# A change to a kernel

A Trainium2 kernel in Tile. Each change is traced through the code before it is run; then its result is given, and at the end why.

## The inputs

From the reference program:

~~~python
D_MODEL = 1024
BATCH = 1
SEQ = 512
DEPTH = 1
RET_HEADS = 4
RET_DK = 128
RET_DV = 256
RET_CHUNK = 128
ROPE_BASE = 10000.0
ATT_PATTERNS = ((128, 1), (512, 4), (2048, 16))
ATT_GROUPS = 3
ATT_HEADS_PER_GROUP = 4
ATT_HEADS = ATT_GROUPS * ATT_HEADS_PER_GROUP
ATT_DH = 128
ATT_QBLOCK = 128
REL_BUCKETS = 32
REL_MAX_EXACT = REL_BUCKETS // 2
REL_MAX_DIST = 2048
N_EXPERTS = 32
TOP_K = 4
D_EXPERT = D_MODEL
SWIGLU_LIMIT = 7.0
SWIGLU_ALPHA = 1.702
MOE_BLOCK = 128
EPS = 1e-6
GN_EPS = 1e-5
RET_QK_W = RET_HEADS * RET_DK
RET_V_W = RET_HEADS * RET_DV
ATT_W = ATT_HEADS * ATT_DH
ATT_OUT_W = ATT_HEADS_PER_GROUP * ATT_DH
IN_SPLITS = (RET_QK_W, RET_QK_W, RET_V_W, RET_V_W, ATT_W, ATT_W, ATT_W, D_MODEL, D_MODEL)
IN_W = 9728
kernel_name = "hybrid_retention_dilated_moe_block"
_drawn_inputs = setup_inputs
def setup_inputs(seed: int = 0) -> dict:
    key = jax.random.key(seed)
    ks = jax.random.split(key, 20)
    D, L, E, F = D_MODEL, DEPTH, N_EXPERTS, D_EXPERT
    nrm = jax.random.normal
    f32 = jnp.float32
    return {
        "x": nrm(ks[0], (BATCH, SEQ, D), f32),
        "c": nrm(ks[1], (BATCH, D), f32),
        "w_ada": nrm(ks[2], (L, D, 6 * D), f32) * (0.5 * D ** -0.5),
        "b_ada": nrm(ks[3], (L, 6 * D), f32) * 0.02,
        "g_mix": 1.0 + 0.02 * nrm(ks[4], (L, D), f32),
        "w_in": nrm(ks[5], (L, D, IN_W), f32) * D ** -0.5,
        "rel_bias": nrm(ks[6], (REL_BUCKETS, ATT_HEADS), f32) * 0.2,
        "w_ret_o": nrm(ks[7], (L, RET_V_W, D), f32) * RET_V_W ** -0.5,
        "w_att_o": nrm(ks[8], (L, ATT_OUT_W, D), f32) * ATT_OUT_W ** -0.5,
        "w_o": nrm(ks[9], (L, D, D), f32) * D ** -0.5,
        "g_ffn": 1.0 + 0.02 * nrm(ks[10], (L, D), f32),
        "w_router": nrm(ks[11], (L, D, E), f32) * D ** -0.5,
        "b_router": nrm(ks[12], (L, E), f32) * 0.01,
        "w_mlp1": nrm(ks[13], (L, E, D, 2 * F), f32) * D ** -0.5,
        "b_mlp1": nrm(ks[14], (L, E, 2 * F), f32) * 0.01,
        "w_mlp2": nrm(ks[15], (L, E, F, D), f32) * F ** -0.5,
        "b_mlp2": nrm(ks[16], (L, E, D), f32) * 0.01,
        "g_final": 1.0 + 0.02 * nrm(ks[17], (D,), f32),
    }
def setup_inputs(seed=0):
    import zlib
    import numpy as np
    out = dict(_drawn_inputs(seed))
    spreads = {}
    factors = {'g_mix': 5.731,
     'rel_bias': 5.897,
     'g_ffn': 3.877,
     'b_router': 6.305,
     'b_mlp1': 8.0,
     'b_mlp2': 64.0,
     'g_final': 8.449}
    for name, (base, spread) in spreads.items():
        noise = np.random.default_rng([zlib.crc32(name.encode()), seed]).standard_normal(out[name].shape)
        drawn = base * np.exp(spread * noise) if base else spread * noise
        out[name] = __import__('jax').numpy.asarray(drawn.astype(out[name].dtype))
    for name, factor in factors.items():
        out[name] = (out[name] * factor).astype(out[name].dtype)
    return out
~~~

## The kernel

This version passes the check below. Parts that the changes do not touch are left out, as marked.

~~~python
import math
from contextlib import ExitStack
import numpy as np
import concourse.bass as bass
import concourse.tile as tile
import concourse.bacc as bacc
from concourse import mybir
from concourse.bass import ds
F32 = mybir.dt.float32
F32R = mybir.dt.float32r
BF = mybir.dt.bfloat16
I32 = mybir.dt.int32
U32 = mybir.dt.uint32
AF = mybir.ActivationFunctionType
OP = mybir.AluOpType
AX = mybir.AxisListType
PSUM = bass.MemoryType.PSUM
P = 128
D = 1024
S = 512
KC = 8
NT = 4
E = 32
CAP = 96
F2 = 2048
EPS = 1e-6
GN_EPS = 1e-5
SCALE = 128 ** -0.5
NEG = -1e30
RQ, RK, RV, RG, AQ, AK, AV, GA, GB = 0, 512, 1024, 2048, 3072, 4608, 6144, 7680, 8704
NRA = 3
NRB = 5
NRC = 4
LH = 6
LL = 4
POOL_SET = (3, 11, 19)
ROWS = S + P
def _bucket(dist):
    dist = np.asarray(dist, np.int32)
    ratio = np.log(np.maximum(dist, 1).astype(np.float32) / np.float32(16)) / np.float32(math.log(2048 / 16))
    large = 16 + (ratio * np.float32(16)).astype(np.int32)
    large = np.minimum(large, 31)
    return np.where(dist < 16, dist, large)
def _constants():
    c = {}
    pos = np.arange(S, dtype=np.float32)
    inv = (np.float32(10000.0) ** (-np.arange(64, dtype=np.float32) / np.float32(64))).astype(np.float32)
    ang = (pos[None, :] * inv[:, None]).astype(np.float32)
    cos, sin = np.cos(ang).astype(np.float32), np.sin(ang).astype(np.float32)
    c["k_rope"] = np.stack([np.concatenate([cos, cos]), np.concatenate([sin, -sin])], 1)
    j = np.arange(P)[:, None]
    x = np.arange(S)[None, :]
    dec = []
    for h in range(4):
# ... lines 55 to 58 left out
    def put(base, t, dist, valid):
        if valid:
            oh[int(_bucket(dist)), base + t] = 1.0
        else:
            oh[32, base + t] = 1.0
    for t in range(384):
        d = 255 - t
        put(0, t, max(d, 0), 0 <= d <= 128)
    for t in range(256):
        m = 127 - t
        put(384, t, 4 * max(m, 0), m >= 0)
        put(640, t, 4 * max(m, 0), m >= 0 and m % 4 == 0)
    c["k_bucket"] = oh
    c["k_flip"] = np.ascontiguousarray(np.eye(P, dtype=np.float32)[::-1])
    m = np.zeros((P, 420), np.float32)
    m[:, 0:128] = np.eye(P)
    m[:, 128:256] = (np.arange(P)[:, None] < np.arange(P)[None, :])
    m[:, 256:352] = np.arange(1, 97)[None, :]
    m[:, 352:384] = np.arange(32)[None, :]
    m[:, 384] = np.arange(P)
    m[:, 385] = S + np.arange(P)
    m[:, 386] = -(S + np.arange(P))
    m[:, 387] = np.arange(P) % 32
    m[:64, 388:420] = np.tile(np.eye(32), (2, 1))
    c["k_misc"] = m
    return c
def body(tc, a, out, dbg=None, stop=None):
    nc = tc.nc
    V, A, G, PE, SP = nc.vector, nc.scalar, nc.gpsimd, nc.tensor, nc.sync
    dbg = dbg or {}
    top = ExitStack()
    cp = top.enter_context(tc.tile_pool(name="const", bufs=1))
    wr = top.enter_context(tc.tile_pool(name="wr", bufs=NRA))
    hlx = ExitStack()
    hl = hlx.enter_context(tc.tile_pool(name="hl", bufs=6))
    def dram(ap, off, dims):
        return bass.AP(tensor=ap.tensor, offset=ap.offset + off, ap=dims)
    def bcast(ap, off, n, parts=P):
        return dram(ap, off, [[0, parts], [1, n]])
    misc = cp.tile([P, 420], F32, name="misc")
    SP.dma_start(misc, a["k_misc"])
    ident = misc[:, 0:128]
    ones_r = cp.tile([P, P], F32, name="ones_r")
    G.memset(ones_r, 1.0)
    mhalf = cp.tile([P, 1], F32, name="mhalf")
    G.memset(mhalf, -0.5)
    xn2 = nc.dram_tensor("s_h2", [ROWS, D], F32).ap()
    acc = nc.dram_tensor("s_acc", [ROWS, D], F32).ap()
    x1d = nc.dram_tensor("s_x1", [S, D], F32).ap()
    modr = nc.dram_tensor("s_mod", [1, 4096], F32).ap()
    btab = nc.dram_tensor("s_bias", [4, 896], F32).ap()
    stA = [nc.dram_tensor(f"s_sta{h}", [S, 2], F32).ap() for h in range(4)]
    stB = [nc.dram_tensor(f"s_stb{h}", [S, 2], F32).ap() for h in range(4)]
    wada, win = a["w_ada"], a["w_in"]
    def load_cols(src, ncols, col0, n, t, kc=KC, eng=SP):
        eng.dma_start(t, dram(src, col0, [[ncols, P], [P * ncols, kc], [1, n]]))
    rms_n = [0]
    def rms_cols(ss, n, eps, pool):
        r = pool.tile([P, 2], F32, name="rms")
        V.tensor_scalar(r[:, 0:1], ss, 1.0 / n, eps, op0=OP.mult, op1=OP.add)
        G.tensor_tensor(r[:, 1:2], r[:, 0:1], mhalf, op=OP.pow)
        return r[:, 1:2]
    p1 = ExitStack()
    psA = p1.enter_context(tc.tile_pool(name="psA", bufs=2, space=PSUM))
    attp = p1.enter_context(tc.tile_pool(name="attp", bufs=1, side="right", reuse_waits="tile"))
    ph = p1.enter_context(tc.tile_pool(name="hT", bufs=1, side="right", reuse_waits="tile"))
    hTh = ph.tile([P, KC, S], F32R, name="hTh")
    hTl = ph.tile([P, KC, S], F32R, name="hTl")
    cvec = cp.tile([P, KC], F32, name="cvec")
    SP.dma_start(cvec, a["c"].rearrange("o (k p) -> p (o k)", p=P))
    csig = cp.tile([P, KC], F32, name="csig")
    A.activation(csig, cvec, AF.Sigmoid)
    cs = cp.tile([P, KC], F32, name="cs")
    V.tensor_mul(cs, cvec, csig)
    def ada_acc(w, pool, n):
        ac = pool.tile([P, n], F32, name="ada_acc", bufs=2)
        V.tensor_scalar(ac, w[:, 0, :], cs[:, 0:1], None, op0=OP.mult)
        for kc in range(1, KC):
            V.scalar_tensor_tensor(ac, w[:, kc, :], cs[:, kc:kc + 1], ac, op0=OP.mult, op1=OP.add)
        return ac
    with ExitStack() as s0:
        p0 = s0.enter_context(tc.tile_pool(name="p0", bufs=1, side="right", reuse_waits="tile"))
        xin = p0.tile([P, NT, D], F32, name="xin")
        xv = a["x"].rearrange("o (t p) d -> p (o t) d", p=P)
        for t in range(NT):
            SP.dma_start(xin[:, t], xv[:, t])
        bcol = p0.tile([P, 16], F32, name="bcol")
        G.dma_start(bcol, dram(a["b_ada"], 0, [[1, P], [P, 16]]))
        gcol = p0.tile([P, KC], F32, name="gcol")
        G.dma_start(gcol, dram(a["g_mix"], 0, [[1, P], [P, KC]]))
        pm = psA.tile([P, 512], F32, name="pm", tag="pt")
        for i in range(4):
            w = p0.tile([P, KC, 256], F32, name="w_ada", bufs=5)
            load_cols(wada, 6144, 1024 + 256 * i, 256, w)
            for nb in range(2):
                for kc in range(KC):
                    PE.matmul(pm[:, 2 * i + nb:2 * i + nb + 1], w[:, kc, nb * P:(nb + 1) * P], cs[:, kc:kc + 1],
                              start=(kc == 0), stop=(kc == KC - 1))
            w = p0.tile([P, KC, 256], F32, name="w_ada", bufs=5)
            load_cols(wada, 6144, 256 * i, 256, w)
            ac = ada_acc(w, p0, 256)
            for nb in range(2):
                PE.matmul(pm[:, 16 + 2 * i + nb:17 + 2 * i + nb], ac[:, nb * P:(nb + 1) * P], ones_r[:, 0:1],
                          start=True, stop=True)
        scol = p0.tile([P, KC], F32, name="scol")
        V.scalar_tensor_tensor(scol, pm[:, 0:8], 1.0, bcol[:, 8:16], op0=OP.add, op1=OP.add)
        gm = p0.tile([P, KC], F32, name="gm")
        V.tensor_mul(gm, scol, gcol)
        sh = p0.tile([P, KC], F32, name="sh")
        V.tensor_add(sh, pm[:, 16:24], bcol[:, 0:8])
        ssq = p0.tile([P, NT], F32, name="ssq")
        xn = p0.tile([P, NT, D], F32, name="xn")
        for t in range(NT):
            A.activation(xn[:, t], xin[:, t], AF.Square, accum_out=ssq[:, t:t + 1])
            r = rms_cols(ssq[:, t:t + 1], D, EPS, p0)
            V.tensor_scalar(xn[:, t], xin[:, t], r, None, op0=OP.mult)
        for kc in range(KC):
            pt = psA.tile([P, S], F32, name="pt", tag="pt")
            for t in range(NT):
                PE.transpose(pt[:, t * P:(t + 1) * P], xn[:, t, kc * P:(kc + 1) * P], ident)
            hf = p0.tile([P, S], F32, name="hf", bufs=2)
            V.tensor_scalar(hf, pt, gm[:, kc:kc + 1], sh[:, kc:kc + 1], op0=OP.mult, op1=OP.add)
            A.activation(hTh[:, kc], hf, AF.Copy)
            V.tensor_sub(hTl[:, kc], hf, hTh[:, kc].bitcast(F32))
    def split(w, n=1024):
        hi = hl.tile([P, n], F32R, name="w_hi", tag="hi")
        lo = hl.tile([P, n], F32R, name="w_lo", tag="lo")
        return hi, lo
    queue = []
    ready = {}
    def want(key, src, ncols, col0, kc=KC):
        queue.append((key, src, ncols, col0, kc))
    def fetch(key):
        while key not in ready:
            two = queue[:2]
            del queue[:2]
            t = wr.tile([P, 2, KC, P], F32, name="w_raw", tag="wr")
            for i, (k, src, ncols, col0, kc) in enumerate(two):
                SP.dma_start(t[:, i, :kc], dram(src, col0, [[ncols, P], [P * ncols, kc], [1, P]]))
                ready[k] = t[:, i, :kc]
        return ready.pop(key)
    def unit(key, mh, ml, kc=KC):
        raw = fetch(key)
        hi = hl.tile([P, KC, P], F32R, name="w_hi", tag="hi")
        lo = hl.tile([P, KC, P], F32R, name="w_lo", tag="lo")
        A.activation(hi[:, :kc], raw, AF.Copy)
        V.tensor_sub(lo[:, :kc], raw, hi[:, :kc].bitcast(F32))
        ps = psA.tile([P, S], F32, name="pp", tag="pp")
        for k in range(kc):
            PE.matmul(ps, hi[:, k], mh[:, k], start=(k == 0), stop=False)
            PE.matmul(ps, hi[:, k], ml[:, k], start=False, stop=False)
            PE.matmul(ps, lo[:, k], mh[:, k], start=False, stop=(k == kc - 1))
        return ps
# ... lines 212 to 227 left out
    atH = attp.tile([P, 4, S], F32R, name="atH")
    atL = attp.tile([P, 4, S], F32R, name="atL")
    s1 = ExitStack()
    p1c = s1.enter_context(tc.tile_pool(name="p1c", bufs=1, side="right", reuse_waits="tile"))
    p1w = s1.enter_context(tc.tile_pool(name="p1w", bufs=2, side="right", reuse_waits="tile"))
    bias = p1c.tile([P, 4, 512], F32, name="bias")
    with ExitStack() as sb:
        pb = sb.enter_context(tc.tile_pool(name="pb", bufs=1, side="right", reuse_waits="tile"))
        rel = pb.tile([33, 12], F32, name="rel")
        G.memset(rel, NEG)
        G.dma_start(rel[0:32], a["rel_bias"])
        bk = pb.tile([33, 896], F32, name="bk")
        G.dma_start(bk, a["k_bucket"])
        bv = pb.tile([4, 896], F32, name="bv")
        for g, (c0, n) in enumerate(((0, 384), (384, 256), (640, 256))):
            pv = psA.tile([P, S], F32, name="pv", tag="pt")
            PE.matmul(pv[:4, :n], rel[:, 4 * g:4 * g + 4], bk[:, c0:c0 + n], start=True, stop=True)
            V.tensor_copy(bv[:, c0:c0 + n], pv[:4, :n])
        G.dma_start(btab, bv)
        bf = pb.tile([P, 4, 512], F32, name="bf")
        for c0, n, o in ((0, 256, 0), (384, 128, 256), (640, 128, 384)):
            G.dma_start(bf[:, :, o:o + n], dram(btab, c0, [[1, P], [896, 4], [1, n]]))
        flip = pb.tile([P, P], F32, name="flip")
        G.dma_start(flip, a["k_flip"])
        for h in range(4):
            pv = psA.tile([P, S], F32, name="pv", tag="pt")
            PE.matmul(pv, flip, bf[:, h], start=True, stop=True)
            V.tensor_copy(bias[:, h], pv)
    def p_order(ap):
        return ap.rearrange("p (a t) -> p t a", t=4)
    for h in range(4):
        qT, kT, vv = [], [], []
        for g in range(3):
            ps = unit((AQ, g, h), hTh, hTl)
            q = p1w.tile([P, S], F32, name=f"q{g}")
# ... lines 263 to 267 left out
        for g in range(3):
            ps = unit((AK, g, h), hTh, hTl)
            k = p1w.tile([P, S], F32, name=f"k{g}")
# ... lines 271 to 275 left out
        s = p1w.tile([P, 8, 256], F32, name="s", bufs=1)
        G.memset(s[:, 0, 0:P], NEG)
        for n in range(NT):
            if n % 2 == 0:
                ps = psA.tile([P, 2, 256], F32, name="sc", tag="ps")
# ... lines 281 to 286 left out
        for T in range(NT):
            if T % 2 == 0:
                ps = psA.tile([P, 2, 256], F32, name="sc", tag="ps")
# ... lines 290 to 293 left out
        st = p1w.tile([P, 8, 2], F32, name="st")
        V.tensor_reduce(st[:, :, 0], s, axis=AX.X, op=OP.max, negate=True)
        for i in range(8):
            A.activation(s[:, i], s[:, i], AF.Exp, bias=st[:, i, 0:1], accum_out=st[:, i, 1:2])
        G.dma_start(dram(stA[h], 0, [[2, P], [256, 4], [1, 2]]), st[:, 0:4])
        G.dma_start(dram(stB[h], 0, [[8, P], [2, 4], [1, 2]]), st[:, 4:8])
        so = p1w.tile([P, 8, 2], F32, name="so")
        G.dma_start(so[:, 0:4], dram(stB[h], 0, [[2, P], [256, 4], [1, 2]]))
        G.dma_start(so[:, 4:8], dram(stA[h], 0, [[8, P], [2, 4], [1, 2]]))
        mn = p1w.tile([P, 8], F32, name="mn")
        V.tensor_tensor(mn, st[:, :, 0], so[:, :, 0], op=OP.min)
        ex = p1w.tile([P, 2, 8], F32, name="ex")
# ... lines 306 to 308 left out
        lw = p1w.tile([P, 2, 8], F32, name="lw")
# ... lines 310 to 313 left out
        f = p1w.tile([P, 8], F32, name="f")
        V.tensor_mul(f, ex[:, 0], lw[:, 1])
        for g in range(3):
            ps = unit((AV, g, h), hTh, hTl)
            vT = p1w.tile([P, S], F32, name="vT")
            if g:
                A.activation(vT.rearrange("p (t a) -> p t a", t=4), p_order(ps), AF.Copy)
            else:
                A.activation(vT, ps, AF.Copy)
            pt = psA.tile([P, NT, P], F32, name="pt", tag="pt")
            for t in range(NT):
                PE.transpose(pt[:, t], vT[:, t * P:(t + 1) * P], ident)
            v = p1w.tile([P, NT, P], F32, name=f"v{g}")
            A.activation(v, pt, AF.Copy)
            vv.append(v)
        for i in range(8):
            V.tensor_scalar(s[:, i], s[:, i], f[:, i:i + 1], None, op0=OP.mult)
        blocks = []
        for n in range(NT):
# ... lines 333 to 338 left out
        po = psA.tile([P, S], F32, name="po", tag="po")
        pview = p_order(po)
        for b0 in range(0, len(blocks), 4):
            grp = blocks[b0:b0 + 4]
            pt = psA.tile([P, NT, P], F32, name="pt", tag="pt")
            for i, (si, b, _, _, _) in enumerate(grp):
                PE.transpose(pt[:, i], s[:, si, b * P:(b + 1) * P], ident)
            pT = p1w.tile([P, NT, P], F32, name="pT")
            if (b0 // 4) % 2:
                A.activation(pT[:, :len(grp)], pt[:, :len(grp)], AF.Copy)
            else:
                V.tensor_copy(pT[:, :len(grp)], pt[:, :len(grp)])
            for i, (_, _, v, kind, t) in enumerate(grp):
                o = po[:, t * P:(t + 1) * P] if kind == "n" else pview[:, t]
                k = b0 + i
                PE.matmul(o, v, pT[:, i], start=(k == 0), stop=(k == len(blocks) - 1), skip_group_check=True)
        A.activation(atH[:, h], po, AF.Copy)
        V.tensor_sub(atL[:, h], po, atH[:, h].bitcast(F32))
    s1.close()
# ... lines 358 to 360 left out
    rp = p1.enter_context(tc.tile_pool(name="rp", bufs=1, side="right", reuse_waits="tile"))
    rtH = rp.tile([P, KC, S], F32R, name="rtH")
    rtL = rp.tile([P, KC, S], F32R, name="rtL")
    s2 = ExitStack()
    p2c = s2.enter_context(tc.tile_pool(name="p2c", bufs=1, side="right", reuse_waits="tile"))
    p2w = s2.enter_context(tc.tile_pool(name="p2w", bufs=2, side="right", reuse_waits="tile"))
    rope = p2c.tile([P, 2, S], F32, name="rope")
    G.dma_start(rope, a["k_rope"])
    dec = p2c.tile([P, 4, S], F32, name="dec")
    G.dma_start(dec, a["k_decay"])
    z = wr.tile([P, D], F32, name="z", tag="wr")
# ... lines 372 to 375 left out
    def gates(h, yn):
        for c in range(2):
            ps = unit((RG, h, c), hTh, hTl)
            sg = p2w.tile([P, S], F32, name="sg")
            A.activation(sg, ps, AF.Sigmoid)
            V.tensor_mul(sg, sg, ps)
            pt = psA.tile([P, NT, P], F32, name="pt", tag="pt")
            for t in range(NT):
                PE.transpose(pt[:, t], yn[:, t, c * P:(c + 1) * P], ident)
            V.tensor_mul(sg, sg, pt.rearrange("p a b -> p (a b)"))
            A.activation(rtH[:, 2 * h + c], sg, AF.Copy)
            V.tensor_sub(rtL[:, 2 * h + c], sg, rtH[:, 2 * h + c].bitcast(F32))
    prev = None
    for h in range(4):
        rot = []
        for base in (RQ, RK):
            ps = unit((base, h), hTh, hTl)
            r = p2w.tile([P, S], F32, name=f"r{base}")
            tmp = p2w.tile([P, S], F32, name="rtmp")
# ... lines 395 to 400 left out
        v = p2w.tile([P, NT, 256], F32, name="rv")
        for c in range(2):
            ps = unit((RV, h, c), hTh, hTl)
            vT = p2w.tile([P, S], F32, name="rvT", bufs=1)
            A.activation(vT, ps, AF.Copy)
            pt = psA.tile([P, NT, P], F32, name="pt", tag="pt")
            for t in range(NT):
                PE.transpose(pt[:, t], vT[:, t * P:(t + 1) * P], ident)
            A.activation(v[:, :, c * P:(c + 1) * P], pt, AF.Copy)
        sT = []
        for j in range(NT):
            n = S - j * P
            ps = psA.tile([P, S], F32, name="rs", tag="ps")
            PE.matmul(ps[:, :n], rk[:, j * P:(j + 1) * P], rq[:, j * P:], start=True, stop=True)
            t = p2w.tile([P, n], F32, name=f"sT{j}", bufs=1)
            V.tensor_mul(t, ps[:, :n], dec[:, h, :n])
            sT.append(t)
        yn = p2w.tile([P, NT, 256], F32, name="yn")
        for i in range(NT):
            if i % 2 == 0:
                po = psA.tile([P, 2, 256], F32, name="y", tag="po")
# ... lines 422 to 424 left out
            bs = p2w.tile([P, 6], F32, name="bs")
            V.bn_stats(bs, y)
            mv = p2w.tile([P, 4], F32, name="mv")
            V.bn_aggr(mv[:, 0:2], bs)
            V.tensor_scalar(mv[:, 2:3], mv[:, 1:2], 1.0, GN_EPS, op0=OP.mult, op1=OP.add)
            G.tensor_tensor(mv[:, 3:4], mv[:, 2:3], mhalf, op=OP.pow)
            V.tensor_scalar(yn[:, i], y, mv[:, 0:1], mv[:, 3:4], op0=OP.subtract, op1=OP.mult)
        gates(h, yn)
    s2.close()
# ... lines 434 to 437 left out
    mp = mpx.enter_context(tc.tile_pool(name="mp", bufs=1))
    mw = s3.enter_context(tc.tile_pool(name="mw", bufs=2, side="right", reuse_waits="tile"))
    mgH = mp.tile([P, KC, S], F32R, name="mgH")
    mgL = mp.tile([P, KC, S], F32R, name="mgL")
    for m in range(KC):
        ps = unit((GB, m), hTh, hTl)
        sb_ = mw.tile([P, S], F32, name="sgb", bufs=1)
        A.activation(sb_, ps, AF.Sigmoid)
        ps = unit((GA, m), hTh, hTl)
        sa_ = mw.tile([P, S], F32, name="sga")
        A.activation(sa_, ps, AF.Sigmoid)
        ps = unit(("wb", m), atH, atL, 4)
        V.tensor_mul(sb_, sb_, ps)
        ps = unit(("wa", m), rtH, rtL)
        V.tensor_mul(sa_, sa_, ps)
        V.tensor_add(sa_, sa_, sb_)
        A.activation(mgH[:, m], sa_, AF.Copy)
        V.tensor_sub(mgL[:, m], sa_, mgH[:, m].bitcast(F32))
        for half in range(2):
            i = 2 * m + half
            w = wr.tile([P, KC, 256], F32, name="w_ada", tag="wr")
            load_cols(wada, 6144, 2048 + 256 * i, 256, w)
            ac = ada_acc(w, mw, 256)
            br = mw.tile([1, 256], F32, name="brow")
            G.dma_start(br, dram(a["b_ada"], 2048 + 256 * i, [[1, 1], [1, 256]]))
            V.tensor_add(ac[0:1], ac[0:1], br)
            pb_ = psA.tile([P, S], F32, name="pb", tag="pt")
            PE.matmul(pb_[0:1, :256], ones_r[:, 0:1], ac, start=True, stop=True)
            r, cc = divmod(i, 4)
            if r == 2:
                gf = mw.tile([1, 256], F32, name="gf")
                G.dma_start(gf, dram(a["g_ffn"], cc * 256, [[1, 1], [1, 256]]))
                V.scalar_tensor_tensor(br, pb_[0:1, :256], 1.0, gf, op0=OP.add, op1=OP.mult)
            else:
                V.tensor_copy(br, pb_[0:1, :256])
            G.dma_start(dram(modr, 256 * i, [[1, 1], [1, 256]]), br)
    if "mg" in dbg:
        SP.dma_start(dbg["mg"].rearrange("(h p) t -> p h t", p=P), mgH.bitcast(F32))
        SP.dma_start(dbg["rows"], bcast(modr, 0, 4096))
    s3.close()
    p1.close()
    mx = ExitStack()
    wb = mx.enter_context(tc.tile_pool(name="wrB", bufs=NRB, side="right", reuse_waits="tile"))
    rt = mx.enter_context(tc.tile_pool(name="rt", bufs=1, side="right", reuse_waits="tile"))
    rk1 = rt.tile([P, NT, E], F32, name="rk1")
    aux = rt.tile([P, NT, E, 6], BF, name="aux")
    selb = rt.tile([P, NT, E], BF, name="selb")
    trib = rt.tile([P, 2, P], BF, name="trib")
    V.tensor_copy(trib[:, 0], misc[:, 128:256])
    V.memset(trib[:, 1], 1.0)
    V.tensor_copy(aux[:, :, :, 0], misc[:, 384:385].to_broadcast([P, NT * E]).rearrange("p (t e) -> p t e", t=NT))
    for t in range(NT):
        G.memset(aux[:, t, :, 1], float(P * t))
    G.memset(aux[:, :, :, 2], 1.0)
    s4 = ExitStack()
    psB = s4.enter_context(tc.tile_pool(name="psB", bufs=2, space=PSUM, reuse_waits="tile"))
    q1 = s4.enter_context(tc.tile_pool(name="q1", bufs=1, side="right", reuse_waits="tile"))
    q2 = s4.enter_context(tc.tile_pool(name="q2", bufs=2, side="right", reuse_waits="tile"))
    hl2 = mpx.enter_context(tc.tile_pool(name="hl2", bufs=2, reuse_waits="tile"))
    wo = []
    for kc in range(KC):
        if kc % 2 == 0:
            w = wr.tile([P, 2, D], F32, name="w_o", tag="wr")
            SP.dma_start(w, dram(a["w_o"], kc * P * D, [[D, P], [P * D, 2], [1, D]]))
        pl = hl if kc < 6 else hl2
        hi = pl.tile([P, D], F32R, name="wo_hi", tag="hi")
        lo = pl.tile([P, D], F32R, name="wo_lo", tag="lo")
        A.activation(hi, w[:, kc % 2], AF.Copy)
        V.tensor_sub(lo, w[:, kc % 2], hi.bitcast(F32))
        wo.append((hi, lo))
    rows3 = q1.tile([P, 3, D], F32, name="rows3")
    for i in range(3):
        G.dma_start(rows3[:, i], bcast(modr, i * D, D))
    gtA, shF, gF = (rows3[:, i] for i in range(3))
    mcol = q1.tile([P, 2, KC], F32, name="mcol")
    G.dma_start(mcol, dram(modr, D, [[1, P], [D, 2], [P, KC]]))
    wrt = q1.tile([P, KC, E], F32, name="wrt")
    G.dma_start(wrt, a["w_router"].rearrange("o (k p) e -> p (o k) e", p=P))
    brt = q1.tile([P, E], F32, name="brt")
    G.dma_start(brt, bcast(a["b_router"], 0, E))
    pl = psB.tile([P, E], F32, name="pl", tag="ms")
    for kc in range(KC):
        PE.matmul(pl, mcol[:, 0, kc:kc + 1].to_broadcast([P, P]), wrt[:, kc], start=(kc == 0), stop=(kc == KC - 1))
    V.tensor_add(brt, pl, brt)
    wrg = q1.tile([P, KC, E], F32, name="wrg")
    V.tensor_tensor(wrg, wrt, mcol[:, 1, :, None].to_broadcast([P, KC, E]), op=OP.mult)
    iota32 = misc[:, 352:384]
    def residual(t):
        rows_t = slice(t * P, (t + 1) * P)
        xt = q2.tile([P, D], F32, name="xt")
        SP.dma_start(xt, a["x"][0, rows_t])
        x1 = q2.tile([P, D], F32, name="x1")
        x1T = q2.tile([P, KC, P], F32, name="x1T", bufs=1)
        ss = q2.tile([P, 4], F32, name="ss")
        pl = psB.tile([P, E], F32, name="pl", tag="ms")
        for n in range(2):
            c = slice(n * 512, (n + 1) * 512)
            o = psB.tile([P, 512], F32, name="o", tag="o", bufs=4)
            for kc in range(KC):
# ... lines 537 to 540 left out
            V.tensor_mul(x1[:, c], o, gtA[:, c])
            V.tensor_add(x1[:, c], x1[:, c], xt[:, c])
            pt = psB.tile([P, NT, P], F32, name="pt", tag="pt")
            for i in range(4):
                PE.transpose(pt[:, i], x1[:, n * 512 + i * P:n * 512 + (i + 1) * P], ident)
            A.activation(x1T[:, 4 * n:4 * n + 4], pt, AF.Copy)
            A.activation(xt[:, c], x1[:, c], AF.Square, accum_out=ss[:, n:n + 1])
            for kc in range(4 * n, 4 * n + 4):
                PE.matmul(pl, x1T[:, kc], wrg[:, kc], start=(kc == 0), stop=(kc == KC - 1))
        V.tensor_add(ss[:, 2:3], ss[:, 0:1], ss[:, 1:2])
        r = rms_cols(ss[:, 2:3], D, EPS, q2)
        lg = q2.tile([P, E], F32, name="lg", bufs=1)
        V.scalar_tensor_tensor(lg, pl, r, brt, op0=OP.mult, op1=OP.add)
        if "lg" in dbg:
            SP.dma_start(dbg["lg"][rows_t], lg)
        m8 = q2.tile([P, 8], F32, name="m8")
        V.max(m8, lg)
        i8 = q2.tile([P, 8], U32, name="i8")
        V.max_index(i8, m8, lg)
        i4 = q2.tile([P, 4], F32, name="i4")
        V.tensor_copy(i4, i8[:, :4])
        oh = q2.tile([P, 4, E], F32, name="oh4", bufs=1)
        V.tensor_tensor(oh, iota32[:, None, :].to_broadcast([P, 4, E]), i4[:, :, None].to_broadcast([P, 4, E]),
                        op=OP.is_equal)
        sel = q2.tile([P, E], F32, name="sel", bufs=1)
        V.tensor_reduce(sel, oh.rearrange("p k e -> p e k"), axis=AX.X, op=OP.add)
        V.tensor_copy(selb[:, t], sel)
        pr = psB.tile([P, E], F32, name="pr", tag="ms")
        for tt in range(t + 1):
            PE.matmul(pr, trib[:, 0 if tt == t else 1], selb[:, tt], start=(tt == 0), stop=(tt == t))
        V.scalar_tensor_tensor(rk1[:, t], pr, 1.0, sel, op0=OP.add, op1=OP.mult)
        nm = q2.tile([P, 2], F32, name="nm")
        V.tensor_scalar(nm[:, 0:1], m8[:, 0:1], -1.0, None, op0=OP.mult)
        e4 = q2.tile([P, 4], F32, name="e4")
        A.activation(e4, m8[:, :4], AF.Exp, bias=nm[:, 0:1], accum_out=nm[:, 1:2])
        V.reciprocal(nm[:, 0:1], nm[:, 1:2])
        V.tensor_tensor(oh, oh, e4[:, :, None].to_broadcast([P, 4, E]), op=OP.mult)
        gt = q2.tile([P, 2, E], F32, name="gt", bufs=1)
        V.tensor_reduce(gt[:, 1], oh.rearrange("p k e -> p e k"), axis=AX.X, op=OP.add)
        V.tensor_scalar(gt[:, 0], gt[:, 1], nm[:, 0:1], None, op0=OP.mult)
        V.tensor_copy(aux[:, t, :, 3], gt[:, 0])
        V.tensor_sub(gt[:, 1], gt[:, 0], aux[:, t, :, 3])
        V.tensor_copy(aux[:, t, :, 4], gt[:, 1])
        V.tensor_sub(aux[:, t, :, 5], gt[:, 1], aux[:, t, :, 4])
        SP.dma_start(x1d[rows_t], x1)
        V.scalar_tensor_tensor(xt, x1, r, gF, op0=OP.mult, op1=OP.mult)
        V.tensor_add(xt, xt, shF)
        SP.dma_start(xn2[rows_t], xt)
# ... lines 589 to 594 left out
    psC = s5.enter_context(tc.tile_pool(name="psC", bufs=2, space=PSUM, reuse_waits="tile"))
    hm = s5.enter_context(tc.tile_pool(name="hm", bufs=1, reuse_waits="tile"))
    wc = s5.enter_context(tc.tile_pool(name="wrC", bufs=NRC, side="right", reuse_waits="tile"))
    m1 = s5.enter_context(tc.tile_pool(name="m1", bufs=1, side="right", reuse_waits="tile"))
    m2 = s5.enter_context(tc.tile_pool(name="m2", bufs=2, side="right", reuse_waits="tile"))
    sel64 = m1.tile([64, E], F32R, name="sel64")
    V.tensor_copy(sel64, misc[:64, 388:420])
    bs = []
    for nm_, n in (("b_mlp1", F2), ("b_mlp2", D)):
        raw = wr.tile([64, n], F32, name="b_raw", tag="wr")
        for hh in range(2):
            G.dma_start(raw[32 * hh:32 * hh + 32], a[nm_][0])
        if n == F2:
            V.tensor_scalar(raw[:, 1::2], raw[:, 1::2], 1.0, None, op0=OP.add)
        b_ = m1.tile([64, n], F32R, name="b_hl" + nm_)
        V.tensor_copy(b_, raw)
# ... lines 611 to 616 left out
    def raw_tile():
        pl, tag = pools[ring[0] % len(pools)]
        ring[0] += 1
        return pl.tile([P, 2048], F32, name="w_moe", tag=tag)
    def high(src):
        hi = hm.tile([P, 1024], F32R, name="w_hi", bufs=LH + 2)
        A.activation(hi, src, AF.Copy)
        return hi
    def low(src, hi, pool):
        lo = hm.tile([P, 1024], F32R, name="w_lo", bufs=LL + 2)
        (G if pool else V).tensor_tensor(lo, src, hi.bitcast(F32), op=OP.subtract)
        return lo
    iota96 = misc[:, 256:352]
    def slot_hot(rk_e):
        oh = m2.tile([P, NT, CAP], BF, name="oh", bufs=1)
        V.tensor_tensor(oh, iota96[:, None, :].to_broadcast([P, NT, CAP]), rk_e[:, :, None].to_broadcast([P, NT, CAP]),
                        op=OP.is_equal)
        return oh
    def slot_sum(oh, aux_e):
        ps = psC.tile([CAP, 8], F32, name="psl", tag="sl", bufs=1)
        for t in range(NT):
            PE.matmul(ps[:, :6], oh[:, t], aux_e[:, t], start=(t == 0), stop=(t == NT - 1))
        return ps
    def slot_rows(ps):
        sl = m2.tile([CAP, 10], F32, name="sl")
        A.activation(sl[:, :6], ps[:, :6], AF.Copy)
        G.tensor_scalar(sl[:, 6:7], sl[:, 2:3], misc[:CAP, 386:387], misc[:CAP, 385:386], op0=OP.mult, op1=OP.add)
        G.tensor_add(sl[:, 7:8], sl[:, 0:1], sl[:, 1:2])
        idx = m2.tile([CAP, 1], I32, name="idx", bufs=4)
        G.tensor_add(sl[:, 9:10], sl[:, 6:7], sl[:, 7:8])
        G.tensor_copy(idx, sl[:, 9:10])
        xg = m2.tile([CAP, D], F32, name="xg")
        G.indirect_dma_start(out=xg, out_offset=None, in_=xn2,
                             in_offset=bass.IndirectOffsetOnAxis(ap=idx[:, :1], axis=0))
        G.tensor_add(sl[:, 8:9], sl[:, 3:4], sl[:, 4:5])
        gate = m2.tile([CAP, 1], F32, name="gate", bufs=4)
        G.tensor_add(gate, sl[:, 8:9], sl[:, 5:6])
        return idx, gate, xg
    def slots(rk_e, aux_e):
        return slot_rows(slot_sum(slot_hot(rk_e), aux_e))
    def turn_pe(xg, q):
        pt = psC.tile([P, 4, CAP], F32, name="pt", tag="pt", bufs=3)
        for i in range(4):
            c = 4 * q + i
            PE.transpose(pt[:, i], xg[:, c * P:(c + 1) * P], ident[:CAP, :CAP])
        return pt
    def turn_copy(pt, q, xh, xl):
        A.activation(xh[:, 4 * q:4 * q + 4], pt, AF.Copy)
        V.tensor_sub(xl[:, 4 * q:4 * q + 4], pt, xh[:, 4 * q:4 * q + 4].bitcast(F32))
    def x_tiles():
        xh = m2.tile([P, KC, CAP], F32R, name="xh")
        xl = m2.tile([P, KC, CAP], F32R, name="xl")
        return xh, xl
    def swiglu_a(u):
        gl = m2.tile([CAP, 256], F32, name="gl")
        V.tensor_scalar(gl, u[:, ::2], 7.0, None, op0=OP.min)
        ln = m2.tile([CAP, 256], F32, name="ln")
        V.tensor_scalar(ln, u[:, 1::2], 8.0, -6.0, op0=OP.min, op1=OP.max)
        sg = m2.tile([CAP, 256], F32, name="sg")
        A.activation(sg, gl, AF.Sigmoid, scale=1.702)
        return gl, ln, sg
    def swiglu_b(gl, ln, sg):
        G.tensor_mul(gl, gl, sg)
        av = m2.tile([CAP, 256], F32, name="av")
        G.tensor_mul(av, ln, gl)
        return av
    def finish(y, gate, idx):
        ys = m2.tile([CAP, D], F32, name="ys", bufs=1)
        for n in range(2):
            A.activation(ys[:, n * 512:(n + 1) * 512], y[n], AF.Copy, scale=gate)
        G.indirect_dma_start(out=acc, out_offset=bass.IndirectOffsetOnAxis(ap=idx[:, :1], axis=0), in_=ys,
                             in_offset=None, compute_op=OP.add)
    def overflow_list():
        pc = psC.tile([E, E], F32, name="pc", tag="pt", bufs=3)
        for t in range(NT):
            PE.matmul(pc, trib[:, 1, :E], selb[:, t], start=(t == 0), stop=(t == NT - 1))
        cn = m1.tile([E, 4, E], F32, name="cn")
        V.tensor_scalar(cn[:, 0], pc, float(CAP), None, op0=OP.is_gt)
        for b in range(2, 6):
            V.scalar_tensor_tensor(cn[:, 0], pc, float(b * CAP), cn[:, 0], op0=OP.is_gt, op1=OP.add)
        V.memset(cn[:, 2], 1.0)
        V.tensor_tensor_scan(cn[:, 1], cn[:, 2], cn[:, 0], 0.0, op0=OP.mult, op1=OP.add)
        V.tensor_scalar(cn[:, 2], cn[:, 1], misc[:E, 384:385], None, op0=OP.is_le)
        V.tensor_mul(cn[:, 3], cn[:, 2], cn[:, 1])
        le = m1.tile([E, 8], F32, name="le")
        V.tensor_reduce(le[:, 0:1], cn[:, 2], axis=AX.X, op=OP.add)
        V.tensor_reduce(le[:, 3:4], cn[:, 3], axis=AX.X, op=OP.max)
        V.tensor_sub(le[:, 4:5], misc[:E, 384:385], le[:, 3:4])
        V.tensor_scalar(le[:, 1:2], le[:, 4:5], 1.0, float(CAP), op0=OP.add, op1=OP.mult)
        V.tensor_copy(le[:, 2:3], cn[:, 1, E - 1:E])
        ld = nc.dram_tensor("s_list", [E, 3], F32).ap()
        G.dma_start(ld, le[:, 0:3])
        lb = m1.tile([P, E, 3], F32, name="lb")
        G.dma_start(lb.rearrange("p a b -> p (a b)"), bcast(ld, 0, 3 * E))
        li = m1.tile([1, E, 3], I32, name="li")
        V.tensor_copy(li, lb[0:1])
# ... lines 713 to 724 left out
    def load(i):
        kind, st, q = tiles[i]
        e, j = divmod(st, 4)
        w = raw_tile()
        if kind == "A":
            src = dram(w1, e * D * F2 + q * 2 * P * F2 + j * 512, [[F2, P], [P * F2, 4], [1, 512]])
            SP.dma_start(w.rearrange("p (k n) -> p k n", k=4), src)
        else:
            src = dram(w2, e * D * D + j * 2 * P * D, [[D, P], [P * D, 2], [1, D]])
            SP.dma_start(w.rearrange("p (k n) -> p k n", k=2), src)
        loaded[i] = w
    def part(i):
        return loaded[i // 2][:, (i % 2) * 1024:(i % 2) * 1024 + 1024]
    def prep_hi(i):
        if i < len(order):
            his[i] = high(part(i))
            if i % 24 in POOL_SET:
                los[i] = low(part(i), his[i], True)
    def prep_lo(i):
        if i >= len(order):
            return
        if i % 24 not in POOL_SET:
            los[i] = low(part(i), his[i], False)
        if i % 2:
            del loaded[i // 2]
            if i // 2 + len(pools) < len(tiles):
                load(i // 2 + len(pools))
# ... lines 752 to 754 left out
    X = {}
    SL = {0: slots(rk1[:, :, 0], aux[:, :, 0])}
# ... lines 757 to 760 left out
    with tc.manual_schedule():
# ... lines 762 to 765 left out
        for i, (kind, st, q) in enumerate(order):
            e, j = divmod(st, 4)
            hi, lo = his.pop(i), los.pop(i)
            if kind == "A":
                if q == 0:
                    S_ = state[st] = {}
                    S_["u"] = psC.tile([CAP, 512], F32, name="u", tag="u")
                    PE.matmul(S_["u"], sel64[:, e:e + 1].to_broadcast([64, CAP]), b1s[:, j * 512:(j + 1) * 512],
                              start=True, stop=False)
                    if j == 0:
                        state["y", e] = [psC.tile([CAP, 512], F32, name="y", tag="y") for _ in range(2)]
# ... lines 777 to 784 left out
                if q == 1 and st:
                    B_ = state[st - 1]
                    B_["pt"] = psC.tile([P, 2, CAP], F32, name="pt", tag="pt", bufs=3)
# ... lines 788 to 798 left out
            else:
                y = state["y", e]
                B_ = state[st]
# ... lines 802 to 810 left out
            if kind == "A":
                if q == 2 and st:
                    B_ = state[st - 1]
                    B_["ah"] = m2.tile([P, 2, CAP], F32R, name="ah")
                    B_["al"] = m2.tile([P, 2, CAP], F32R, name="al")
# ... lines 816 to 825 left out
            else:
                if st + 1 < nstep:
                    N_ = state[st + 1]
# ... lines 829 to 834 left out
                if st == nstep - 2 and q == 1:
                    B_ = state[st + 1]
                    B_["pt"] = psC.tile([P, 2, CAP], F32, name="pt", tag="pt", bufs=3)
                    for k in range(2):
                        PE.transpose(B_["pt"][:, k], B_["av"][:, k * P:(k + 1) * P], ident[:CAP, :CAP])
                    B_["ah"] = m2.tile([P, 2, CAP], F32R, name="ah")
                    B_["al"] = m2.tile([P, 2, CAP], F32R, name="al")
# ... lines 842 to 844 left out
    with tc.For_i(0, extra) as it:
        ev = nc.values_load(li[0:1, ds(it, 1), 0:1], min_val=0, max_val=E - 1)
        bo = m1.tile([P, 1], F32, name="bo")
        V.tensor_copy(bo, lb[:, ds(it, 1), 1:2])
        rke = m1.tile([P, NT], F32, name="rke")
        V.tensor_scalar(rke, rk1[:, :, ds(ev, 1)].rearrange("p t o -> p (t o)"), bo, None, op0=OP.subtract)
        axe = m1.tile([P, NT, 6], BF, name="axe")
        V.tensor_copy(axe, aux[:, :, ds(ev, 1), :].rearrange("p t o c -> p t (o c)"))
        idx, gate, xg = slots(rke, axe)
        bb1 = wr.tile([1, F2], F32, name="bb1", tag="wr")
        SP.dma_start(bb1, a["b_mlp1"][0, ds(ev, 1)])
        V.tensor_scalar(bb1[:, 1::2], bb1[:, 1::2], 1.0, None, op0=OP.add)
        bb2 = wr.tile([1, D], F32, name="bb2", tag="wr")
        SP.dma_start(bb2, a["b_mlp2"][0, ds(ev, 1)])
        xT = wr.tile([P, KC, CAP], F32, name="xT", tag="wr")
        for q in range(2):
            pt = psC.tile([P, 4, CAP], F32, name="pt", tag="pt", bufs=3)
# ... lines 862 to 865 left out
        y = [psC.tile([CAP, 512], F32, name="y", tag="y") for _ in range(2)]
        for j in range(4):
            u = psC.tile([CAP, 512], F32, name="u", tag="u")
            PE.matmul(u, ones_r[0:1, :CAP], bb1[:, j * 512:(j + 1) * 512], start=True, stop=False)
            for hf in range(2):
                w = wb.tile([P, 4, 512], F32, name="w_x1", tag="wb")
# ... lines 872 to 876 left out
            pt = psC.tile([P, 2, CAP], F32, name="pt", tag="pt", bufs=3)
            for i in range(2):
                PE.transpose(pt[:, i], av[:, i * P:(i + 1) * P], ident[:CAP, :CAP])
            aT = m2.tile([P, 2, CAP], F32, name="aT", bufs=1)
            V.tensor_copy(aT, pt)
            w = wb.tile([P, 2, D], F32, name="w_x2", tag="wb")
# ... lines 883 to 890 left out
    gl2 = wr.tile([P, 2, D], F32, name="gl2", tag="wr")
    G.dma_start(gl2[:, 0], bcast(modr, 3 * D, D))
    G.dma_start(gl2[:, 1], bcast(a["g_final"], 0, D))
    for t in range(NT):
        at = wb.tile([P, 2, D], F32, name="at", tag="wb")
# ... lines 896 to 899 left out
        ss = m2.tile([P, 1], F32, name="ss")
# ... lines 901 to 907 left out
_INS = ["x", "c", "w_ada", "b_ada", "g_mix", "w_in", "rel_bias", "w_ret_o", "w_att_o", "w_o", "g_ffn", "w_router",
        "b_router", "w_mlp1", "b_mlp1", "w_mlp2", "b_mlp2", "g_final"]
def kernel(**inputs):
# ... lines 911 to 915 left out
    for k, v in arrays.items():
        aps[k[3:] if k.startswith("in_") else k] = nc.dram_tensor(
            k, v.shape, mybir.dt.from_np(v.dtype), kind="ExternalInput").ap()
    out = nc.dram_tensor("out_0_dram", (1, S, D), F32, kind="ExternalOutput").ap()
# ... lines 920 to 924 left out
~~~

## The check

Each version is built for the chip and then run in the instruction-level simulator with its race detector on. The run must end, and the outputs must be finite and agree with the reference within bounds. A version can fail by a data race, a semaphore race, a deadlock, NaN or inf, wrong values, a read of memory that it has not written, or a refusal by the build. The simulator fills memory that was never written with NaN and refuses most reads of bytes that still belong to an earlier tile. Tile gives a tile its slot at its first write; tiles of one tag take their slots in the order in which the code first writes them, while other ready work may be reordered; a deadlock over slots is found when the kernel is built.

## Change 1, to the kernel above

~~~diff
--- before.py
+++ after.py
@@ -102,6 +102,9 @@
     G.memset(ones_r, 1.0)
     mhalf = cp.tile([P, 1], F32, name="mhalf")
     G.memset(mhalf, -0.5)
+    wrt = cp.tile([P, KC, E], F32, name="wrt")
+    brt = cp.tile([P, E], F32, name="brt")
+    wrg = cp.tile([P, KC, E], F32, name="wrg")
     xn2 = nc.dram_tensor("s_h2", [ROWS, D], F32).ap()
     acc = nc.dram_tensor("s_acc", [ROWS, D], F32).ap()
     x1d = nc.dram_tensor("s_x1", [S, D], F32).ap()
@@ -146,40 +149,41 @@
         G.dma_start(bcol, dram(a["b_ada"], 0, [[1, P], [P, 16]]))
         gcol = p0.tile([P, KC], F32, name="gcol")
         G.dma_start(gcol, dram(a["g_mix"], 0, [[1, P], [P, KC]]))
-        pm = psA.tile([P, 512], F32, name="pm", tag="pt")
-        for i in range(4):
-            w = p0.tile([P, KC, 256], F32, name="w_ada", bufs=5)
-            load_cols(wada, 6144, 1024 + 256 * i, 256, w)
-            for nb in range(2):
-                for kc in range(KC):
-                    PE.matmul(pm[:, 2 * i + nb:2 * i + nb + 1], w[:, kc, nb * P:(nb + 1) * P], cs[:, kc:kc + 1],
-                              start=(kc == 0), stop=(kc == KC - 1))
+        ssq = p0.tile([P, NT], F32, name="ssq")
+        xnT = p0.tile([P, KC, S], F32, name="xnT")
+        for t in range(NT):
+            xn = p0.tile([P, D], F32, name="xn", bufs=2)
+            A.activation(xn, xin[:, t], AF.Square, accum_out=ssq[:, t:t + 1])
+            r = rms_cols(ssq[:, t:t + 1], D, EPS, p0)
+            A.activation(xn, xin[:, t], AF.Copy, scale=r)
+            for q in range(2):
+                pt = psA.tile([P, 4, P], F32, name="pt", tag="pt")
+                for i in range(4):
+                    PE.transpose(pt[:, i], xn[:, (4 * q + i) * P:(4 * q + i + 1) * P], ident)
+                A.activation(xnT[:, 4 * q:4 * q + 4, t * P:(t + 1) * P], pt, AF.Copy)
+        pm = psA.tile([P, 512], F32, name="pm", tag="ps")
+        for i, on_pe in ((0, 1), (4, 0), (1, 1), (5, 0), (2, 1), (6, 0), (7, 0), (3, 0)):
             w = p0.tile([P, KC, 256], F32, name="w_ada", bufs=5)
             load_cols(wada, 6144, 256 * i, 256, w)
-            ac = ada_acc(w, p0, 256)
+            if not on_pe:
+                ac = ada_acc(w, p0, 256)
             for nb in range(2):
-                PE.matmul(pm[:, 16 + 2 * i + nb:17 + 2 * i + nb], ac[:, nb * P:(nb + 1) * P], ones_r[:, 0:1],
-                          start=True, stop=True)
+                o = pm[:, 2 * i + nb:2 * i + nb + 1]
+                if on_pe:
+                    for kc in range(KC):
+                        PE.matmul(o, w[:, kc, nb * P:(nb + 1) * P], cs[:, kc:kc + 1], start=(kc == 0), stop=(kc == KC - 1))
+                else:
+                    PE.matmul(o, ac[:, nb * P:(nb + 1) * P], ones_r[:, 0:1], start=True, stop=True)
         scol = p0.tile([P, KC], F32, name="scol")
-        V.scalar_tensor_tensor(scol, pm[:, 0:8], 1.0, bcol[:, 8:16], op0=OP.add, op1=OP.add)
+        V.scalar_tensor_tensor(scol, pm[:, 8:16], 1.0, bcol[:, 8:16], op0=OP.add, op1=OP.add)
         gm = p0.tile([P, KC], F32, name="gm")
         V.tensor_mul(gm, scol, gcol)
         sh = p0.tile([P, KC], F32, name="sh")
-        V.tensor_add(sh, pm[:, 16:24], bcol[:, 0:8])
-        ssq = p0.tile([P, NT], F32, name="ssq")
-        xn = p0.tile([P, NT, D], F32, name="xn")
-        for t in range(NT):
-            A.activation(xn[:, t], xin[:, t], AF.Square, accum_out=ssq[:, t:t + 1])
-            r = rms_cols(ssq[:, t:t + 1], D, EPS, p0)
-            V.tensor_scalar(xn[:, t], xin[:, t], r, None, op0=OP.mult)
+        V.tensor_add(sh, pm[:, 0:8], bcol[:, 0:8])
         for kc in range(KC):
-            pt = psA.tile([P, S], F32, name="pt", tag="pt")
-            for t in range(NT):
-                PE.transpose(pt[:, t * P:(t + 1) * P], xn[:, t, kc * P:(kc + 1) * P], ident)
-            hf = p0.tile([P, S], F32, name="hf", bufs=2)
-            V.tensor_scalar(hf, pt, gm[:, kc:kc + 1], sh[:, kc:kc + 1], op0=OP.mult, op1=OP.add)
-            A.activation(hTh[:, kc], hf, AF.Copy)
-            V.tensor_sub(hTl[:, kc], hf, hTh[:, kc].bitcast(F32))
+            A.activation(hTh[:, kc], xnT[:, kc], AF.Identity, bias=sh[:, kc:kc + 1], scale=gm[:, kc:kc + 1])
+            V.tensor_scalar(xnT[:, kc], xnT[:, kc], gm[:, kc:kc + 1], sh[:, kc:kc + 1], op0=OP.mult, op1=OP.add)
+            (G if kc in (3, 6) else V).tensor_tensor(hTl[:, kc], xnT[:, kc], hTh[:, kc].bitcast(F32), op=OP.subtract)
     def split(w, n=1024):
         hi = hl.tile([P, n], F32R, name="w_hi", tag="hi")
         lo = hl.tile([P, n], F32R, name="w_lo", tag="lo")
@@ -364,6 +368,8 @@
     s2 = ExitStack()
     p2c = s2.enter_context(tc.tile_pool(name="p2c", bufs=1, side="right", reuse_waits="tile"))
     p2w = s2.enter_context(tc.tile_pool(name="p2w", bufs=2, side="right", reuse_waits="tile"))
+    G.dma_start(wrt, a["w_router"].rearrange("o (k p) e -> p (o k) e", p=P))
+    G.dma_start(brt, bcast(a["b_router"], 0, E))
     rope = p2c.tile([P, 2, S], F32, name="rope")
     G.dma_start(rope, a["k_rope"])
     dec = p2c.tile([P, 4, S], F32, name="dec")
@@ -509,19 +515,15 @@
     for i in range(3):
         G.dma_start(rows3[:, i], bcast(modr, i * D, D))
     gtA, shF, gF = (rows3[:, i] for i in range(3))
-    mcol = q1.tile([P, 2, KC], F32, name="mcol")
+    mcol = cp.tile([P, 2, KC], F32, name="mcol")
     G.dma_start(mcol, dram(modr, D, [[1, P], [D, 2], [P, KC]]))
-    wrt = q1.tile([P, KC, E], F32, name="wrt")
-    G.dma_start(wrt, a["w_router"].rearrange("o (k p) e -> p (o k) e", p=P))
-    brt = q1.tile([P, E], F32, name="brt")
-    G.dma_start(brt, bcast(a["b_router"], 0, E))
-    pl = psB.tile([P, E], F32, name="pl", tag="ms")
-    for kc in range(KC):
-        PE.matmul(pl, mcol[:, 0, kc:kc + 1].to_broadcast([P, P]), wrt[:, kc], start=(kc == 0), stop=(kc == KC - 1))
-    V.tensor_add(brt, pl, brt)
-    wrg = q1.tile([P, KC, E], F32, name="wrg")
-    V.tensor_tensor(wrg, wrt, mcol[:, 1, :, None].to_broadcast([P, KC, E]), op=OP.mult)
     iota32 = misc[:, 352:384]
+    def router_consts():
+        V.tensor_tensor(wrg, wrt, mcol[:, 1, :, None].to_broadcast([P, KC, E]), op=OP.mult)
+        pl = psB.tile([P, E], F32, name="pl", tag="ms")
+        for kc in range(KC):
+            PE.matmul(pl, mcol[:, 0, kc:kc + 1].to_broadcast([P, P]), wrt[:, kc], start=(kc == 0), stop=(kc == KC - 1))
+        V.tensor_add(brt, pl, brt)
     def residual(t):
         rows_t = slice(t * P, (t + 1) * P)
         xt = q2.tile([P, D], F32, name="xt")
@@ -529,7 +531,6 @@
         x1 = q2.tile([P, D], F32, name="x1")
         x1T = q2.tile([P, KC, P], F32, name="x1T", bufs=1)
         ss = q2.tile([P, 4], F32, name="ss")
-        pl = psB.tile([P, E], F32, name="pl", tag="ms")
         for n in range(2):
             c = slice(n * 512, (n + 1) * 512)
             o = psB.tile([P, 512], F32, name="o", tag="o", bufs=4)
@@ -538,6 +539,8 @@
                 PE.matmul(o, mgH[:, kc, rows_t], hi, start=(kc == 0), stop=False)
                 PE.matmul(o, mgH[:, kc, rows_t], lo, start=False, stop=False)
                 PE.matmul(o, mgL[:, kc, rows_t], hi, start=False, stop=(kc == KC - 1))
+            if t == 0 and n == 0:
+                router_consts()
             V.tensor_mul(x1[:, c], o, gtA[:, c])
             V.tensor_add(x1[:, c], x1[:, c], xt[:, c])
             pt = psB.tile([P, NT, P], F32, name="pt", tag="pt")
@@ -546,6 +549,8 @@
             A.activation(x1T[:, 4 * n:4 * n + 4], pt, AF.Copy)
             A.activation(xt[:, c], x1[:, c], AF.Square, accum_out=ss[:, n:n + 1])
             for kc in range(4 * n, 4 * n + 4):
+                if kc == 0:
+                    pl = psB.tile([P, E], F32, name="pl", tag="ms")
                 PE.matmul(pl, x1T[:, kc], wrg[:, kc], start=(kc == 0), stop=(kc == KC - 1))
         V.tensor_add(ss[:, 2:3], ss[:, 0:1], ss[:, 1:2])
         r = rms_cols(ss[:, 2:3], D, EPS, q2)
@@ -668,9 +673,9 @@
         xl = m2.tile([P, KC, CAP], F32R, name="xl")
         return xh, xl
     def swiglu_a(u):
-        gl = m2.tile([CAP, 256], F32, name="gl")
+        gl = m2.tile([CAP, 256], F32, name="gl", bufs=1)
         V.tensor_scalar(gl, u[:, ::2], 7.0, None, op0=OP.min)
-        ln = m2.tile([CAP, 256], F32, name="ln")
+        ln = m2.tile([CAP, 256], F32, name="ln", bufs=1)
         V.tensor_scalar(ln, u[:, 1::2], 8.0, -6.0, op0=OP.min, op1=OP.max)
         sg = m2.tile([CAP, 256], F32, name="sg")
         A.activation(sg, gl, AF.Sigmoid, scale=1.702)
~~~

### Trace

1. Hunks in order.
   - `const` pool: `wrt`, `brt` and `wrg` become `cp` tiles.
   - Ada/norm stage: per-token-tile `xn` (bufs=2), new `xnT`, `pm` under tag "ps", one column order `2 * i + nb` for all eight weight blocks, `hf` removed, `hTh` by `AF.Identity`, `hTl` partly on `G`.
   - s2: two `G.dma_start` calls into `wrt` and `brt`.
   - s4: `mcol` in `cp`; router constants moved into `router_consts()`.
   - `residual`: a call at t=0, n=0; `pl` created at kc==0.
   - `swiglu_a`: `gl` and `ln` get bufs=1.

2. Do the `pm` columns match their readers? Weight columns 256*i go to pm columns 2i and 2i+1. Blocks i=0..3 cover weights 0..1023 (shift) in pm 0:8, and i=4..7 cover 1024..2047 (scale) in pm 8:16. The old code read offset 1024 as scale. The list (0,4,1,5,2,6,7,3) names each of 0..7 once. First trip: i=0 on PE, columns 0 and 1. Middle: i=5 by `ada_acc`, columns 10 and 11. Last: i=3, columns 6 and 7. `scol` reads `pm[:, 8:16]` with `bcol[:, 8:16]`, and `sh` reads `pm[:, 0:8]` with `bcol[:, 0:8]`. The indices agree, and all 16 columns are written.

3. Can one group's `start=True` spoil another in the same bank? The Trainium skill's page on PSUM says that `first_mm` clears the written bits of the whole bank in the touched quadrants, not the data. Each kc group of eight finishes before the next group in code, and same-bank TensorE writes of one tile keep queue order, with matmuls landing in issue order. A finished column is never added to again. Closed.

4. PSUM banks: psA has tags pt, pp, ps and po, two each, which is 8 banks. `pm` moves from "pt" to "ps", whose next user is `sc`, so no tag is added. `pm` holds one "ps" slot until `sh` is read; the transposes use "pt" and wait for nothing in `pm`. No slot cycle.

5. Normalisation. For t=0 `xn` is written as Square scratch with `accum_out` to `ssq[:, 0:1]`; `rms_cols` gives r; `A.activation(xn, xin[:, t], AF.Copy, scale=r)` overwrites it. A [P,1] scale with Copy is already used in `finish` with `scale=gate`. q=0 transposes columns 0..511 into `xnT[:, 0:4, 0:128]`, q=1 into `xnT[:, 4:8, 0:128]`. At t=3 the last write is `xnT[:, 4:8, 384:512]`. All 8 x 512 are filled. At t=2 `xn` reuses slot 0, after the transposes of t=0, which need only `xin`, r and "pt" slots. `rms` is single-slot: its reader at t is the scaled Copy, which does not depend on t+1. Closed.

6. `w_ada` has 5 slots for 8 tiles. The sixth load waits for block 0's matmuls, which need `cs` and the first load only; the eighth waits for block 1's. The two `ada_acc` slots turn over after their two matmuls. No wait points forwards.

7. `hTh`/`hTl`. `A` reads `xnT[:, kc]`, then `V.tensor_scalar` rewrites it in place: a write after a read on another engine, ordered by Tile's tracking. The in-place operands coincide exactly, so they are not a partial overlap. `hTl` subtracts `hTh` from the new `xnT`, so a rounding difference between the engines lands in the low part. At kc=3 and 6 `G` does the subtraction; its operands are all SBUF, and `low` already writes an F32R tile from `G`. `AF.Identity` takes per-partition bias and scale, which ACTIVATE allows; gm and sh are written earlier. Closed.

8. SBUF, ada stage, bytes per partition. const: 1696+512+4*32 = 2336, plus wrt 1024, brt 128, wrg 1024, mcol 64 = 4576. wr 24576, hl 49152, attp 16384, hT 32768; subtotal 127456. p0: xin 16384, xnT 16384, xn 8192, w_ada 40960, ada_acc 2048, small 256 = 84224. Total 211680 against about 208 KiB. It fits by about 1,200.

9. Retention stage, which now also carries the larger const: 127456 + rp 32768 = 160224. p2c 12288; p2w: r0 and r512 8192, rtmp 4096, rv 8192, rvT 2048, sT 5120, yn 8192, sg 4096, bs and mv 128. Total 212576, room about 250. Lines 395-400 and 422-424 are unseen, so an unlisted tile there cannot be excluded.

10. MoE stage: const 4576, wr 24576, wrB 40960, rt 2816, hm 14*4096 = 57344, wrC 32768. m1 printed: sel64 128, biases 12288, cn 512, le 32, lb 384, li 384, bo, rke and axe 128 = 13856. m2 with gl and ln at 1024 each: about 35776. Total 212672, room about 160; an `rms` tile in the tail would take 64 more. The change adds 2240 to const and takes back 2048, a net 192 over the passing version. Tight, but within the limit on what is printed.

11. Router tiles: who writes before the first read? `wrt` and `brt` are written by `G.dma_start` in s2, whole tiles, in a pool that stays open. `mcol` is loaded from `modr` after the s3 stores to it, under the same DRAM tensor name, as before. `router_consts` writes `wrg` wholly, then `pl`, then `brt` in place. The call stands before the first `wrg` read and before `lg` reads `brt`. The calls of `residual` are left out; `pr` reads `selb[:, tt]` for all tt up to t, so t=0 comes first. Closed.

12. The name `pl`: in `router_consts` it is local; in `residual` it is assigned at kc==0 in n=0, then used for n=1 and `lg`. Tag "ms" order becomes router pl, pl(0), pr(0), pl(1), pr(1), over two slots. pr(0) takes the router's slot once `V.tensor_add(brt, pl, brt)` has run, which depends only on `mcol`, `wrt` and `brt`. That add precedes `V.tensor_mul(x1[:, c], o, gtA[:, c])` in code and does not need it. The 24 matmuls into `o` target another bank, so the router group disturbs nothing.

13. `gl` and `ln` with one slot under `manual_schedule`: is `swiglu_a` of step st+1 written before `swiglu_b` of st? The calls are in omitted lines. Printed lines bound them: transposes for st-1 are placed at kind "A", q == 1 of step st, and need `av`, the result of `swiglu_b(st-1)`. `swiglu_a(st)` needs the full `u` of st, whose accumulation starts at q == 0 and runs through the later q. Hence b(st-1) precedes a(st). At the end, `B_["av"]` of st+1 is read in step nstep-2, q == 1, after its own pair and with no later a. V's write of `gl` waits only on `G.tensor_mul(av, ln, gl)` of the previous step, which waits on an earlier `sg`. No cycle. In the `For_i` loop the pair serves one j at a time.

14. The riskiest new accesses are the in-place `xnT` rewrite, closed in step 7, and the single-slot `gl`, closed in step 13 by the `av` transposes. The remaining doubt is space, with about 250 and about 160 bytes left and some lines unseen; if that failed, the build would refuse first. No printed line shows a fault, so the forecast is a pass.

Verdict before the run: it passes the check (chance of passing: 82 in 100).

### Result

The version passed the check.

## Why change 1 passed

A near version read memory that it had not written, or went out of bounds:

~~~text
RuntimeError: Attempt to read data for sbuf tensor wrg_72 (id: 11) accessed memory that's uninitialized
~~~

From that version to this one (the hunks that bear on the fault; 2 others are left out):

~~~diff
--- before.py
+++ after.py
@@ -536,6 +535,4 @@
             c = slice(n * 512, (n + 1) * 512)
             o = psB.tile([P, 512], F32, name="o", tag="o", bufs=4)
-            if t == 0 and n == 1:
-                router_consts()
             for kc in range(KC):
                 hi, lo = (g[:, c] for g in wo[kc])
@@ -543,4 +540,6 @@
                 PE.matmul(o, mgH[:, kc, rows_t], lo, start=False, stop=False)
                 PE.matmul(o, mgL[:, kc, rows_t], hi, start=False, stop=(kc == KC - 1))
+            if t == 0 and n == 0:
+                router_consts()
             V.tensor_mul(x1[:, c], o, gtA[:, c])
             V.tensor_add(x1[:, c], x1[:, c], xt[:, c])
~~~

The easiest thing to break was the order between `router_consts()` and the first read of `wrg`. That helper is now the only writer: `V.tensor_tensor(wrg, wrt, mcol[:, 1, :, None].to_broadcast([P, KC, E]), op=OP.mult)`. In `residual`, the pass n=0 already runs `PE.matmul(pl, x1T[:, kc], wrg[:, kc], start=(kc == 0), stop=(kc == KC - 1))` for kc 0 to 3. The condition `if t == 0 and n == 0:` stands before that loop, so `wrg` is filled whole first, and the later matmuls have a writer to wait for.

The near version called the helper under `if t == 0 and n == 1:`. Its n=0 matmuls therefore read `wrg` ahead of its only write. The message names `wrg_72` and says `uninitialized`; it does not name the reading instruction, which is likely the kc=0 matmul. The 2 hunks left out of the diff are marked as not bearing on the fault.

The deciding rule comes from the code's own order and the message: the bytes of a tile that a `PE.matmul` reads must be written, in code order, before that read. The unchanged kernel wrote `wrg` before defining `residual`.

On a chip. No chip run of this version is shown, and a pass in the simulator leaves that open.

The trace in hindsight. Step 11 decided it: "The call stands before the first `wrg` read". It states the order without running n=0, where kc 0 to 3 read `wrg`.

One slip. Step 13's "V's write of `gl` waits only on `G.tensor_mul(av, ln, gl)`": `gl` is also read by the Sigmoid and by `G.tensor_mul(gl, gl, sg)`. Both precede that product, so the closing holds.

Step 13 otherwise rests on left-out lines for where the `swiglu_a` and `swiglu_b` calls and most transposes stand, and step 11 infers the unseen `residual` calls.

The sums in steps 8 to 10 recount to 211680, 212576 and 212672. The result settles the doubts about space and about a deadlock from the single slots. Step 14 ranked `xnT` and `gl` as riskiest; the near version failed on `wrg`.

To carry over. When the setup of a shared tile moves into a helper called inside a loop, run the first trip by hand and check that the call stands before that trip's first read, not merely before a later trip's.
